# A change to a kernel

A Trainium2 kernel in Tile for eight cores. Each change is traced through the code before it is run; then its result is given, and at the end why.

## The inputs

From the reference program:

~~~python
D_MODEL = 1024
BATCH = 1
SEQ = 256
DEPTH = 2
CONV_DIM = D_MODEL // 2
CONV_WIDTH = 31
POOL_WINDOWS = (2, 4, 8, 16)
N_POOL_GROUPS = len(POOL_WINDOWS)
POOL_DIM = D_MODEL // 2
POOL_GROUP_DIM = POOL_DIM // N_POOL_GROUPS
POOL_GROUP_OUT = D_MODEL // N_POOL_GROUPS
IN_SPLITS = (CONV_DIM, 2 * CONV_DIM, 2 * CONV_DIM + POOL_DIM, 2 * CONV_DIM + POOL_DIM + D_MODEL)
IN_COLS = 2 * CONV_DIM + POOL_DIM + 2 * D_MODEL
D_FF = 2816
N_EXPERTS = 8
TOP_K = 2
D_FF_EXPERT = 3584
RMS_EPS = 1e-6
LN_EPS = 1e-5
kernel_name = "hybrid_conv_pool_gated_moe_trunk"
_drawn_inputs = setup_float32
def setup_float32(seed: int = 0) -> dict:
    key = jax.random.key(0)
    ks = iter(jax.random.split(key, 32))
    n_dense = (DEPTH + 1) // 2
    n_moe = DEPTH // 2
    f32 = jnp.float32
    def nrm(shape, scale):
        return jax.random.normal(next(ks), shape, f32) * scale
    def gain(shape):
        return 1.0 + 0.02 * jax.random.normal(next(ks), shape, f32)
    return {
        "x": nrm((BATCH, SEQ, D_MODEL), 1.0),
        "mix_norm": gain((DEPTH, D_MODEL)),
        "w_in": nrm((DEPTH, D_MODEL, IN_COLS), D_MODEL ** -0.5),
        "conv_dw": nrm((DEPTH, CONV_WIDTH, CONV_DIM), CONV_WIDTH ** -0.5),
        "conv_dw_b": nrm((DEPTH, CONV_DIM), 0.02),
        "conv_ln_g": gain((DEPTH, CONV_DIM)),
        "conv_ln_b": nrm((DEPTH, CONV_DIM), 0.02),
        "w_conv_out": nrm((DEPTH, CONV_DIM, D_MODEL), CONV_DIM ** -0.5),
        "w_pool": nrm((DEPTH, N_POOL_GROUPS, POOL_GROUP_DIM, POOL_GROUP_OUT), POOL_GROUP_DIM ** -0.5),
        "pool_scale": gain((DEPTH, D_MODEL)),
        "w_out": nrm((DEPTH, D_MODEL, D_MODEL), D_MODEL ** -0.5),
        "ffn_norm": gain((DEPTH, D_MODEL)),
        "dense_w_gate": nrm((n_dense, D_MODEL, D_FF), D_MODEL ** -0.5),
        "dense_w_up": nrm((n_dense, D_MODEL, D_FF), D_MODEL ** -0.5),
        "dense_w_down": nrm((n_dense, D_FF, D_MODEL), D_FF ** -0.5),
        "router_w": nrm((n_moe, D_MODEL, N_EXPERTS), D_MODEL ** -0.5),
        "moe_w_gate": nrm((n_moe, N_EXPERTS, D_MODEL, D_FF_EXPERT), D_MODEL ** -0.5),
        "moe_w_up": nrm((n_moe, N_EXPERTS, D_MODEL, D_FF_EXPERT), D_MODEL ** -0.5),
        "moe_w_down": nrm((n_moe, N_EXPERTS, D_FF_EXPERT, D_MODEL), D_FF_EXPERT ** -0.5),
        "final_norm": gain((D_MODEL,)),
    }
def setup_float32(seed=0):
    import zlib
    import numpy as np
    out = dict(_drawn_inputs(seed))
    spreads = {}
    factors = {}
    for name, (base, spread) in spreads.items():
        noise = np.random.default_rng([zlib.crc32(name.encode()), seed]).standard_normal(out[name].shape)
        drawn = base * np.exp(spread * noise) if base else spread * noise
        out[name] = __import__('jax').numpy.asarray(drawn.astype(out[name].dtype))
    for name, factor in factors.items():
        out[name] = (out[name] * factor).astype(out[name].dtype)
    return out
def setup_inputs():
    return {k: jnp.asarray(v).astype(jnp.bfloat16) for k, v in setup_float32(0).items()}
~~~

## The kernel

This version passes the check below. Parts that the changes do not touch are left out, as marked.

~~~python
import numpy as np
import ml_dtypes
from concourse import bass, mybir
BF = mybir.dt.bfloat16
F32 = mybir.dt.float32
I32 = mybir.dt.int32
AF = mybir.ActivationFunctionType
ALU = mybir.AluOpType
AX = mybir.AxisListType
T = 256
D = 1024
C = 96
FF = 3584
NFT = FF // 128
EIGHT = ("core_a", "core_b", "hbm")
GROUPS = [list(range(8))]
WINDOWS = (2, 4, 8, 16)
def input_shard_spec():
    return {
        "conv_dw": (None, None, EIGHT),
        "conv_dw_b": (None, EIGHT),
        "conv_ln_g": (None, EIGHT),
        "conv_ln_b": (None, EIGHT),
        "w_conv_out": (None, None, EIGHT),
        "w_pool": (None, ("core_a", "core_b"), None, "hbm"),
        "pool_scale": (None, EIGHT),
        "w_out": (None, None, EIGHT),
        "dense_w_gate": (None, None, EIGHT),
        "dense_w_up": (None, None, EIGHT),
        "dense_w_down": (None, EIGHT, None),
        "router_w": (None, EIGHT, None),
        "moe_w_gate": (None, EIGHT, None, None),
        "moe_w_up": (None, EIGHT, None, None),
        "moe_w_down": (None, EIGHT, None, None),
    }
CB = {}
CB_N = 0
def _tables():
    p = np.arange(128)
    blocks = [
        ("ident", np.eye(128)),
        ("utri", (p[:, None] <= p[None, :]).astype(np.float32)),
# ... lines 43 to 53 stand in the diff
    for n, a in blocks:
        boff[n] = (o, a.shape[1])
        o += a.shape[1]
    cb = np.concatenate([a for _, a in blocks], 1).astype(ml_dtypes.bfloat16)
    foff, o = {}, 0
    for n, a in fblocks:
        foff[n] = (o, a.shape[1])
# ... lines 61 to 67 stand in the diff
        d = t[None, :] - t[:, None]
# ... lines 69 to 75 stand in the diff
def kernel(tc, ins, outs):
    nc = tc.nc
    out = outs[0]
    cb_np, boff, cf_np, foff, pcb_np, pcf_np = _tables()
    cb_d = nc.inline_tensor(cb_np, name="cb_tab")
    cf_d = nc.inline_tensor(cf_np, name="cf_tab")
    pcb_d = nc.inline_tensor(pcb_np, name="pcb_tab")
    pcf_d = nc.inline_tensor(pcf_np, name="pcf_tab")
    pid = nc.partition_id()
    V, A, PE, G = nc.vector, nc.scalar, nc.tensor, nc.gpsimd
    ld = nc.sync
    A.preload_act_table_set("silu_and_others")
    from contextlib import ExitStack
    es = ExitStack()
    const = es.enter_context(tc.sbuf_pool(name="const", bufs=1))
    late = es.enter_context(tc.sbuf_pool(name="late", bufs=1))
    work = es.enter_context(tc.sbuf_pool(name="work", bufs=2))
    ps = es.enter_context(tc.psum_pool(name="ps", bufs=6))
    psa = es.enter_context(tc.psum_pool(name="psa", bufs=2))
    gu = es.enter_context(tc.sbuf_pool(name="gu", bufs=1))
    def pst(name="pt"):
        return ps.tile([128, 512], F32, name=name, tag="ps")
    def psb(name="pb"):
# ... lines 99 to 105 stand in the diff
        return cb[:, o:o + w]
    def Fc(n):
        o, w = foff[n]
        return cf[:, o:o + w]
    order = es.enter_context(tc.manual_schedule(engines={
        mybir.EngineType.PE, mybir.EngineType.DVE, mybir.EngineType.Activation, mybir.EngineType.SP}))
    early_cm = tc.sbuf_pool(name="early", bufs=1)
    early = early_cm.__enter__()
    def rsqrt(y, x, a):
        V.tensor_scalar(y.bitcast(I32), x.bitcast(I32), -0.5, float(0x5F375A86), ALU.mult, ALU.add)
        V.tensor_tensor(a, x, y, ALU.mult)
        V.tensor_tensor(a, a, y, ALU.mult)
        V.scalar_tensor_tensor(x, a, -10.0 / 3.0, a, ALU.add, ALU.mult)
        V.tensor_scalar(x, x, 0.375, 1.875, ALU.mult, ALU.add)
        V.tensor_tensor(y, y, x, ALU.mult)
    xt = early.tile([128, 3, D], BF, name="xt", tag="xt_wdd")
    for i in range(2):
        ld.dma_start(out=xt[:, i, :], in_=ins["x"][0, i * 128:(i + 1) * 128, :])
    A.dma_start(out=cb[:, 0:128], in_=cb_d[:, 0:128])
    xo = early.tile([128, 2, 128], BF, name="xo")
    rows = const.tile([16, 128], BF, name="rows")
    rowb = const.tile([24, 128], BF, name="rowb")
    dwr = const.tile([62, 128], BF, name="dwr")
    COL_MIX0, COL_MIX1, COL_FFN0, COL_FFN1 = 0, 8, 16, 24
    def dup(ap):
        return ap.unsqueeze(1).broadcast_to((ap.shape[0], 2, 64))
    A.dma_start(out=rows[:], in_=ins["mix_norm"][:, :].rearrange("l (k p) -> (l k) p", p=128))
    A.dma_start(out=dwr[:].rearrange("r (h c) -> r h c", h=2), in_=dup(ins["conv_dw"][:, :, :].rearrange("l k c -> (l k) c")))
    G.dma_start(out=rowb[0:16, :], in_=ins["ffn_norm"][:, :].rearrange("l (k p) -> (l k) p", p=128))
    G.dma_start(out=rowb[16:18, :], in_=ins["pool_scale"][:, :])
    for r, nm in ((18, "conv_dw_b"), (20, "conv_ln_g"), (22, "conv_ln_b")):
        G.dma_start(out=rowb[r:r + 2, :].rearrange("r (h c) -> r h c", h=2), in_=dup(ins[nm][:, :]))
    rw_b = const.tile([128, 8], BF, name="rw_b")
    G.dma_start(out=rw_b[:], in_=ins["router_w"][0, :, :])
    vf = const.tile([128, 40], F32, name="vf")
    dwf = const.tile([128, 62], F32, name="dwf")
    wi = ins["w_in"]
    def load_win1(pool):
        w = pool.tile([128, 8, 512], BF, name="win1", tag="win")
        wl = wi[1].rearrange("(k p) c -> p k c", p=128)
        for kk in (0, 4):
            k4 = slice(kk, kk + 4)
# ... lines 148 to 153 left out
    def load_win(l, pool):
        w = pool.tile([128, 8, 512], BF, name=f"win{l}", tag="win")
# ... lines 156 to 162 left out
    def load_rest(l, pool):
        wp = pool.tile([128, 128], BF, name=f"wp{l}")
        q(wp[:], ins["w_pool"][l, 0, :, :], 64)
        wc = pool.tile([64, 8, 128], BF, name=f"wc{l}")
        q(wc[:], ins["w_conv_out"][l].rearrange("(r p) c -> p r c", p=64), 256)
        wo = pool.tile([128, 8, 128], BF, name=f"wo{l}")
        q(wo[:], ins["w_out"][l].rearrange("(p k) c -> p k c", k=8), 256)
        return wp, wc, wo
    win = [load_win(0, early), None]
    queue = []
    def q(dst, src, kb):
        queue.append((dst, src, kb))
    def burst(inst, kb):
        first = inst
        while queue and kb > 0:
            d, sr, n = queue.pop(0)
            i = ld.dma_start(out=d, in_=sr)
            kb -= n
            if first is not None:
                tc.add_manual_dep(i.ins, first.ins.name, mybir.DependencyInfo(
                    mybir.DependencyClass.Sync, mybir.DependencyReason.DATA), reason="paced weight stream")
                first = None
    ld.dma_start(out=xo[:], in_=ins["x"][0, :, bass.ds(pid * 128, 128)].rearrange("(i p) c -> p i c", p=128))
    ld.dma_start(out=cb[:, 128:], in_=cb_d[:, 128:])
    ld.dma_start(out=pcf[:], in_=pcf_d[bass.ds(pid, 1), :, :].rearrange("a p f -> (a p) f"))
    ld.dma_start(out=pcb[:], in_=pcb_d[bass.ds(pid, 1), :, :].rearrange("a p f -> (a p) f"))
    ld.dma_start(out=cf[:], in_=cf_d[:, :])
    rest = [load_rest(0, early), None]
    wdg = early.tile([128, 8, 352], BF, name="wdg")
    for kk in range(0, 8, 2):
        q(wdg[:, kk:kk + 2, :], ins["dense_w_gate"][0].rearrange("(k p) c -> p k c", p=128)[:, kk:kk + 2, :], 176)
    STt = late.tile([128, 8, 4], F32, name="st")
    ST = [STt, STt]
    Yt = late.tile([64, 8, 2, 128], BF, name="y")
    Y = [Yt, Yt]
    Mt = late.tile([128, 8, T], BF, name="m")
    M = [Mt, Mt]
    Lp = Mt
    Xa = late.tile([128, 8, T], BF, name="x")
    Xb = Xa
    SSa = late.tile([128, 8, 2], F32, name="ss")
    SSb = SSa
    XT = Xa[:].rearrange("p r (i f) -> p r i f", i=2)
    LG = late.tile([128, 8, 18], F32, name="lg")
    cc_cm = tc.collective(replica_groups=GROUPS, sems=13,
                          shared_outs=[t[:] for t in (STt, Yt, Mt, Xa, SSa, LG)])
    cc = cc_cm.__enter__()
    sem_i = [0]
    def bcast(dst, src, pat, kind="repeat", **kw):
        s = cc.sems[sem_i[0]]
# ... lines 213 to 218 stand in the diff
    pw = psb("pw")
    PE.transpose(pw[:, 0:62], dwr[:], B("ident")[0:62, 0:62])
    V.tensor_scalar(dwf[:], pw[:, 0:62], 0.5, None, ALU.mult)
    hT = early.tile([128, 8, T], BF, name="hT", tag="hT")
    ss0 = work.tile([128, 2], F32, name="ss0", bufs=1)
    hx_t = early.tile([128, 8, 352], BF, name="hx", tag="hx_wdu")
    hx = hx_t[:].rearrange("p k f -> p (k f)")[:, 0:D]
    for i in range(2):
        A.activation(hx, xt[:, i, :], AF.Square, accum_out=ss0[:, i:i + 1])
    for k in range(8):
        pt = psb()
        for i in range(2):
            PE.transpose(pt[:, i * 128:(i + 1) * 128], xt[:, i, k * 128:(k + 1) * 128], B("ident"))
        V.tensor_scalar(hT[:, k, :], pt[:, 0:T], vf[:, k:k + 1], None, ALU.mult)
    wdu = early.tile([128, 8, 352], BF, name="wdu", tag="hx_wdu")
    for kk in range(0, 8, 2):
        q(wdu[:, kk:kk + 2, :], ins["dense_w_up"][0].rearrange("(k p) c -> p k c", p=128)[:, kk:kk + 2, :], 176)
    wdd = early.tile([128, 3, D], BF, name="wdd", tag="xt_wdd")
    for m in range(2):
        q(wdd[:, m, :], ins["dense_w_down"][0, m * 128:(m + 1) * 128, :], 256)
# ... lines 239 to 249 stand in the diff
            t = gu.tile([128, 8, 512], BF, name=f"{nm}{j}", tag=f"{nm}{j}")
            src = ins[nm][0, 0].rearrange("(k p) c -> p k c", p=128)
            for kk in range(8):
                q(t[:, kk, :], src[:, kk, j * 512:(j + 1) * 512], 128)
            lst.append(t)
# ... lines 255 to 261 stand in the diff
        PE.transpose(pv[:, 0:24], rowb[:], B("ident")[0:24, 0:24])
        V.tensor_copy(vf[:, 16:40], pv[:, 0:24])
    def prep_c():
        pt = psb("pxo")
        for i in range(2):
            PE.transpose(pt[:, i * 128:(i + 1) * 128], xo[:, i, :], B("ident"))
        V.tensor_copy(xres[:], pt[:, 0:T])
# ... lines 269 to 275 stand in the diff
            dgs[l] = late.tile([128, 31, 128], BF, name="diag", tag="diag")
        for k in ks:
            s1 = dwf[:, l * 31 + k:l * 31 + k + 1]
            if eng is A:
                A.activation(dgs[l][:, k, :], B("ident"), AF.Copy, scale=s1)
            else:
                eng.tensor_scalar(dgs[l][:, k, :], B("ident"), s1, None, ALU.mult)
    o375 = const.tile([128, 128], F32, name="o375")
    G.memset(o375[:], 1.0)
    u2 = late.tile([128, 286], BF, name="u2", tag="u2")
    V.memset(u2[0:64, 0:30], 0.0)
    burst(None, 1150)
    def get_rstd(SS, fill=()):
        rr = work.tile([128, 8], F32, name="rr")
        if SS is None:
            ss = ss0[:]
        else:
            V.tensor_reduce(rr[:, 0:2], SS[:].rearrange("p r f -> p f r"), AX.X, ALU.add)
            ss = rr[:, 0:2]
        V.tensor_scalar(rr[:, 2:4], ss, 1.0 / D, 1e-6, ALU.mult, ALU.add)
        rt = work.tile([128, 2], F32, name="rt")
        rsqrt(rt[:], rr[:, 2:4], rr[:, 4:6])
        dr = work.tile([128, 2, 128], F32, name="dr", tag="f", bufs=5)
        pr = pst("pr")
        for i in range(2):
            V.tensor_scalar(dr[:, i, :], B("ident"), rt[:, i:i + 1], None, ALU.mult)
            PE.matmul(pr[:, i * 128:(i + 1) * 128], o375[:], dr[:, i, :], start=True, stop=True)
        rbc = work.tile([128, T], F32, name="rbc", bufs=1)
        A.activation(rbc[:], pr[:, 0:T], AF.Copy)
        return rbc, rt
    def mixer(l, X, SS):
        w = win[l]
        wp, wc, wo = rest[l]
        pab = pst("pab")
        for k in range(8):
            PE.matmul(pab[:, 0:T], w[:, k, 0:128], X[:, k, :], start=k == 0, stop=k == 7)
        if l == 0:
            diag(0, range(22, 31), G)
            diag(0, range(13, 22), A)
            diag(0, range(0, 6), V)
        rbc_t, rtok = get_rstd(SS)
        rbc = rbc_t[:]
        if l == 0:
            diag(0, range(6, 13), V)
        src = work.tile([128, T], F32, name="sab", tag="f", bufs=5)
        V.tensor_tensor(src[:], pab[:, 0:T], rbc, ALU.mult)
        th = work.tile([64, T], F32, name="th", tag="f", bufs=5)
        A.activation(th[:], src[64:128, 0:T], AF.Tanh, scale=0.5)
        V.scalar_tensor_tensor(u2[0:64, 30:286], th[:], 1.0, src[0:64, 0:T], ALU.add, ALU.mult)
        A.activation(u2[64:128, 0:158], u2[0:64, 128:286], AF.Copy)
        if l == 0:
            prep_b()
        dwb = vf[:, 34 + l:35 + l]
        def p_proj():
            pp = pst("pp")
            for i in range(2):
                for k in range(8):
                    PE.matmul(pp[:, i * 128:(i + 1) * 128], X[:, k, i * 128:(i + 1) * 128], w[:, k, 128:256],
                              start=k == 0, stop=k == 7)
            return pp
        def gates():
            pg = pst("pg")
            for q in range(2):
                for k in range(8):
                    PE.matmul(pg[:, q * T:(q + 1) * T], w[:, k, 256 + 128 * q:384 + 128 * q], X[:, k, :],
                              start=k == 0, stop=k == 7)
            return pg
        pp = p_proj()
        pg = gates() if l else None
        pk = work.tile([128, 2, 128], BF, name="pk", tag="h", bufs=6)
        sg = work.tile([128, 512], F32, name="sg", bufs=1)
        def gate_scale():
            for q in range(2):
                V.tensor_tensor(sg[:, q * T:(q + 1) * T], pg[:, q * T:(q + 1) * T], rbc, ALU.mult)
            A.activation(sg[:], sg[:], AF.Tanh, scale=0.5)
        pc = pst("pc")
        for k in range(31):
            PE.matmul(pc[:, 0:128], dgs[l][:, k, :], u2[:, k:k + 128], start=k == 0, stop=k == 30)
        for i in range(2):
            A.activation(pk[:, i, :], pp[:, i * 128:(i + 1) * 128], AF.Copy, scale=rtok[:, i:i + 1])
        if l:
            gate_scale()
        v16 = work.tile([128, 128], BF, name="v16", bufs=1)
        A.activation(v16[:], pc[:, 0:128], AF.Identity, bias=dwb)
        sq = work.tile([128, 128], BF, name="vsq", bufs=1)
        V.tensor_tensor(sq[:], v16[:], v16[:], ALU.mult)
        p2 = pst("p2")
        PE.matmul(p2[:, 0:2], v16[:], B("hsel"), start=True, stop=True)
        PE.matmul(p2[:, 2:4], sq[:], B("hsel"), start=True, stop=True)
        sts = work.tile([128, 4], F32, name="sts")
        ev = V.tensor_copy(sts[:], p2[:, 0:4])
        bcast(ST[l][:], sts[:], "R p f -> S p R f")
        burst(ev, (1300, 1300)[l])
        pvt = psa.tile([128, 1024], BF, name="pvt", tag="psa")
# ... lines 370 to 375 stand in the diff
        dts = work.tile([128, T], BF, name="dts", tag="h", bufs=6)
        A.activation(dts[:], pd[:, 0:T], AF.Copy)
        py = pst("py")
        PE.matmul(py[:, 0:T], wp[:], dts[:], start=True, stop=True)
        if l == 0:
            prep_c()
        S4 = work.tile([128, 16], F32, name="S4", bufs=1)
        V.tensor_reduce(S4[:, 0:4], ST[l][:].rearrange("p r f -> p f r"), AX.X, ALU.add)
        mu, va, rs, sa = S4[:, 0:2], S4[:, 4:6], S4[:, 6:8], S4[:, 8:10]
        V.scalar_tensor_tensor(va, mu, -1.0, mu, ALU.mult, ALU.mult)
        V.tensor_tensor(va, S4[:, 2:4], va, ALU.add)
        V.tensor_scalar(va, va, 0.0, 1e-5, ALU.max, ALU.add)
        rsqrt(rs, va, sa)
        zt = work.tile([128, 128], BF, name="zt", bufs=1)
        for h in range(2):
            V.tensor_scalar(zt[:, 64 * h:64 * h + 64], pvt[:, 64 * h:64 * h + 64], S4[:, h:h + 1], S4[:, 6 + h:7 + h],
                            ALU.subtract, ALU.mult)
        pz = psb("pz")
        PE.transpose(pz[:, 0:128], zt[:], B("ident"))
        ys = work.tile([128, 128], BF, name="ys", bufs=1)
# ... lines 396 to 401 stand in the diff
        tp = work.tile([128, T], F32, name="tp", bufs=1)
        V.scalar_tensor_tensor(tp[:], py[:, 0:T], vf[:, 32 + l:33 + l], sg[:, T:2 * T], ALU.mult, ALU.mult)
        pyc = pst("pyc")
        for r in range(8):
            PE.matmul(pyc[:, 0:T], wc[:, r, :], Y[l][:, r, :, :], start=r == 0, stop=r == 7)
        m1 = work.tile([128, T], F32, name="m1", tag="f", bufs=5)
        V.tensor_tensor(m1[:], pyc[:, 0:T], sg[:, 0:T], ALU.mult)
        ms = work.tile([128, T], BF, name="ms", tag="h", bufs=6)
# ... lines 410 to 415 stand in the diff
        for r in range(8):
            PE.matmul(px[:, 0:T], wo[:, r, :], M[l][:, r, :], start=r == 0, stop=r == 7)
        return px
    def send_x(delta, xold, g, X, SS, nm, kb):
        xrg = work.tile([128, T], F32, name="xrg", tag="f", bufs=5)
        V.tensor_scalar(xrg[:], xold[:], g, None, ALU.mult)
        xg = work.tile([128, T], BF, name="xg", tag="h", bufs=6)
        V.scalar_tensor_tensor(xg[:], delta, g, xrg[:], ALU.mult, ALU.add)
        bcast(X[:], xg[:], "R p f -> S p R f")
        xnew = const.tile([128, T], F32, name=nm, tag="xres", bufs=2)
        V.tensor_tensor(xnew[:], delta, xold[:], ALU.add)
        sq = work.tile([128, T], BF, name="sq", tag="h", bufs=6)
        A.activation(sq[:], xnew[:], AF.Square)
        p1 = pst("p1")
        for i in range(2):
            PE.matmul(p1[:, i:i + 1], sq[:, i * 128:(i + 1) * 128], B("ones")[:, 0:1], start=True, stop=True)
        s1 = work.tile([128, 2], F32, name="s1")
# ... lines 433 to 438 stand in the diff
    act = early.tile([128, 3, T], BF, name="act")
    diag(1, range(12, 24), V)
    pgu = []
    for m in range(3):
        n = 128 if m < 2 else 96
        pgt = pst("pgt")
        pgu.append(pgt)
        for k in range(8):
            PE.matmul(pgt[0:n, 0:T], wdg[:, k, m * 128:m * 128 + n], Xa[:, k, :], start=k == 0, stop=k == 7)
        for k in range(8):
            PE.matmul(pgt[0:n, T:2 * T], wdu[:, k, m * 128:m * 128 + n], Xa[:, k, :], start=k == 0, stop=k == 7)
        if m == 0:
            rbc, _ = get_rstd(SSa)
    for m in range(3):
        n = 128 if m < 2 else 96
        pgt = pgu[m]
        gt = work.tile([128, T], F32, name="gt", tag="f", bufs=5)
        V.tensor_tensor(gt[0:n], pgt[0:n, 0:T], rbc[0:n], ALU.mult)
        A.activation(gt[0:n], gt[0:n], AF.Silu)
        ut = work.tile([128, T], F32, name="ut", tag="f", bufs=5)
        V.tensor_tensor(ut[0:n], pgt[0:n, T:2 * T], rbc[0:n], ALU.mult)
        V.tensor_tensor(act[0:n, m, :], gt[0:n], ut[0:n], ALU.mult)
    diag(1, range(24, 31), V)
    Pt = early.tile([128, 8, T], BF, name="ptl", tag="hT")
    for qq in range(4):
        pd = pst("pdn")
        for s in range(2):
            d = 2 * qq + s
            for m in range(3):
                n = 128 if m < 2 else 96
                PE.matmul(pd[:, s * T:(s + 1) * T], wdd[0:n, m, d * 128:(d + 1) * 128], act[0:n, m, :],
                          start=m == 0, stop=m == 2)
        if qq % 2:
            ev = A.activation(Pt[:, 2 * qq:2 * qq + 2, :], pd[:], AF.Copy)
        else:
# ... lines 474 to 483 stand in the diff
    src = ins["moe_w_down"][0, 0].rearrange("(k p) c -> p k c", p=128)
    late_dn = [(4, "moe_w_gate0"), (5, "moe_w_up0"), (6, "moe_w_gate1")]
    for j in range(4):
        wd_t[j] = dn.tile([128, 4, D], BF, name=f"wdn{j}")
    def load_dn(js, h):
        for j in js:
            for kk in range(4):
# ... lines 491 to 515 stand in the diff
    V.tensor_reduce(L[:], LG[:].rearrange("p r f -> p f r"), AX.X, ALU.add)
# ... lines 517 to 571 stand in the diff
            wd_t[j] = t[:].rearrange("p (a b) f -> p a (b f)", a=4)
# ... lines 573 to 601 stand in the diff
            for k in range(8):
                PE.matmul(pm[:, 0:C], wg_t[j][:, k, o:o + 128], hg[:, k, :], start=k == 0, stop=k == 7)
            for k in range(8):
                PE.matmul(pm[:, C:2 * C], wu_t[j][:, k, o:o + 128], hg[:, k, :], start=k == 0, stop=k == 7)
# ... lines 606 to 665 stand in the diff
~~~

## The check

Each version is built for the chip and then run in the instruction-level simulator with its race detector on. The run must end, and the outputs must be finite and agree with the reference within bounds. A version can fail by a data race, a semaphore race, a deadlock, NaN or inf, wrong values, a read of memory that it has not written, or a refusal by the build. The simulator fills memory that was never written with NaN and refuses most reads of bytes that still belong to an earlier tile. Tile gives a tile its slot at its first write; tiles of one tag take their slots in the order in which the code first writes them, while other ready work may be reordered; a deadlock over slots is found when the kernel is built. The race detector takes semaphore waits and drains, with what follows from them, as order. Queue order serves between TensorE's matmuls and transposes, except in the row-tile case below; on another engine it does not order a compute instruction's write after an earlier compute instruction's read, whatever the distance. It also counts as data races, when nothing orders them, two engines on one PSUM bank and 32-partition quadrant, reads included; two matmuls from different row tiles of one tiling mode into one bank and quadrant; and two Pool instructions in which different Q7 cores both read or both write the same 16 partitions, the cores being counted from each operand's start partition. A wait on an engine's compute instruction covers its earlier compute instructions. Most reads of SBUF or PSUM bytes last written under another tensor's name are refused, padding included.

## Change 1, to the kernel above

~~~diff
--- before.py
+++ after.py
@@ -43,11 +43,11 @@
         ("hsel", (p[:, None] // 64 == np.arange(2)[None, :]) / 512.0),
         ("ones", np.ones((128, 2))),
         ("onesq", np.ones((128, 128))),
-        ("fsel", (p[:, None] % 16 == np.arange(32)[None, :]).astype(np.float32)),
+        ("fsel", np.concatenate([(p[:, None] % 16 + 16 * i == np.arange(32)[None, :]) for i in range(2)], 1)),
         ("iota", np.broadcast_to(np.where(np.arange(1, 289) <= 256, np.arange(1, 289), 0)[None, :], (128, 288))),
     ]
     fblocks = [
-        ("pair", ((p[:, None] // 64 == p[None, :] // 64) & (p[:, None] % 32 == p[None, :] % 32)) / 1024.0),
+        ("pair", (p[:, None] % 32 == p[None, :] % 32) / 1024.0),
         ("onesf", np.ones((128, 1))),
     ]
     boff, o = {}, 0
@@ -61,7 +61,7 @@
         o += a.shape[1]
     cf = np.concatenate([a for _, a in fblocks], 1).astype(np.float32)
     t = np.arange(256)
-    pcb = np.zeros((8, 128, 384 + 32), np.float32)
+    pcb = np.zeros((8, 128, 384), np.float32)
     pcf = np.zeros((8, 128, 16), np.float32)
     for c in range(8):
         w = WINDOWS[c // 2]
@@ -69,7 +69,6 @@
         band = ((d >= 0) & (d < w)) / np.minimum(t + 1, w)[None, :] - (d == 0)
         pcb[c, :, 0:256] = band[0:128, :]
         pcb[c, :, 256:384] = band[128:, 128:]
-        pcb[c, :, 384:400] = p[:, None] == 16 * c + np.arange(16)[None, :]
         pcf[c, :, c] = 1.0
         pcf[c, :, 8:8 + c] = 1.0
     return cb, boff, cf, foff, pcb.astype(ml_dtypes.bfloat16), pcf
@@ -99,7 +98,7 @@
         return ps.tile([128, 1024], BF, name=name, tag="ps")
     cb = const.tile([128, cb_np.shape[1]], BF, name="cb")
     cf = const.tile([128, cf_np.shape[1]], F32, name="cf")
-    pcb = const.tile([128, 416], BF, name="pcb")
+    pcb = const.tile([128, 384], BF, name="pcb")
     pcf = const.tile([128, 16], F32, name="pcf")
     def B(n):
         o, w = boff[n]
@@ -213,6 +212,13 @@
         sem_i[0] += 1
         inc = cc.remote_dma_broadcast_einops(dst, src, remote_sem=s, **{kind: pat}, **kw)
         cc.wait_inc(s, inc, acquire=[dst])
+    wsrc = const.tile([128, 256], BF, name="wsrc")
+    V.memset(wsrc[:], 1.0)
+    pwarm = psa.tile([128, 512], F32, name="pwarm", tag="psa")
+    def warm(n):
+        for _ in range(n):
+            PE.matmul(pwarm[:, 0:256], wsrc[:, 0:128], wsrc[:], start=True, stop=True)
+    warm(14)
     pv = psb("pv")
     PE.transpose(pv[:, 0:16], rows[:], B("ident")[0:16, 0:16])
     V.tensor_copy(vf[:, 0:16], pv[:, 0:16])
@@ -239,11 +245,10 @@
     q(wdd[0:96, 2, :], ins["dense_w_down"][0, 256:352, :], 192)
     win[1] = load_win1(late)
     rest[1] = load_rest(1, late)
-    gfin = const.tile([128, 512], BF, name="gfin")
+    gfin = const.tile([128, 256], BF, name="gfin")
     for j in range(4):
-        hh = j % 2
         q(gfin[32 * j:32 * j + 32, :],
-          ins["final_norm"][hh * 512:(hh + 1) * 512].rearrange("(o c) -> o c", o=1).broadcast_to((32, 512)), 32)
+          ins["final_norm"][j * 256:(j + 1) * 256].rearrange("(o c) -> o c", o=1).broadcast_to((32, 256)), 32)
     wg_t, wu_t = [], []
     for j in range(7):
         for nm, lst in (("moe_w_gate", wg_t), ("moe_w_up", wu_t)):
@@ -255,7 +260,6 @@
     xres = const.tile([128, T], F32, name="xres0", tag="xres", bufs=2)
     gown = const.tile([128, 3], F32, name="gown")
     gtmp = const.tile([128, 8], F32, name="gtmp")
-    rwg = const.tile([128, 8], F32, name="rwg")
     g_mix1, g_ffn0, g_ffn1 = gown[:, 0:1], gown[:, 1:2], gown[:, 2:3]
     def prep_b():
         pv = psb("pv")
@@ -269,7 +273,6 @@
         for n, c0 in ((0, COL_MIX1), (1, COL_FFN0), (2, COL_FFN1)):
             V.tensor_tensor(gtmp[:], vf[:, c0:c0 + 8], pcf[:, 0:8], ALU.mult)
             V.tensor_reduce(gown[:, n:n + 1], gtmp[:], AX.X, ALU.add)
-        V.tensor_scalar(rwg[:], rw_b[:], g_ffn1, None, ALU.mult)
     dgs = {}
     def diag(l, ks, eng):
         if l not in dgs:
@@ -370,6 +373,8 @@
         PE.transpose(pvt[:, 0:128], v16[:], B("ident"))
         if l == 0:
             pg = gates()
+        else:
+            warm(12)
         pd = pst("pd")
         PE.matmul(pd[:, 0:256], pk[:, 0, :], pcb[:, 0:256], start=True, stop=False)
         PE.matmul(pd[:, 128:256], pk[:, 1, :], pcb[:, 256:384], start=False, stop=True)
@@ -396,6 +401,7 @@
         ev = A.activation(ys[:], pz[:, 0:128], AF.Silu, scale=vf[:, 36 + l:37 + l], bias=vf[:, 38 + l:39 + l])
         bcast(Y[l][:], ys[:], "R (h c) t -> S c R h t", sizes=dict(h=2))
         burst(ev, (900, 900)[l])
+        warm(12)
         if l == 0:
             gate_scale()
         V.tensor_scalar(sg[:], sg[:], 0.5, 0.5, ALU.mult, ALU.add)
@@ -410,6 +416,7 @@
         ev = V.tensor_tensor(ms[:], m1[:], tp[:], ALU.add)
         bcast(M[l][:], ms[:], "R (a k) t -> S (R a) k t", sizes=dict(k=8))
         burst(ev, (800, 800)[l])
+        warm(12)
         if l == 0:
             diag(1, range(0, 12), V)
         px = pst("px")
@@ -433,6 +440,7 @@
         ev = V.tensor_copy(s1[:], p1[:, 0:2])
         bcast(SS[:], s1[:], "R p f -> S p R f")
         burst(ev, kb)
+        warm(10)
         return xnew
     px = mixer(0, hT, None)
     xres1 = send_x(px[:, 0:T], xres, g_ffn0, Xa, SSa, "xres1", 2000)
@@ -474,10 +482,13 @@
             V.tensor_copy(Pt[:, 2 * qq:2 * qq + 2, :], pd[:])
     bcast(Lp[:], Pt[:], "R p S f -> S p R f", kind="rearrange")
     burst(ev, 800)
+    warm(12)
     pl = pst("pl")
     for r in range(8):
         PE.matmul(pl[:, 0:T], B("ident"), Lp[:, r, :], start=r == 0, stop=r == 7)
     xres2 = send_x(pl[:, 0:T], xres1, g_mix1, Xb, SSb, "xres2", 1500)
+    xres2g = const.tile([128, T], F32, name="xres2g")
+    G.tensor_scalar(xres2g[:], xres2[:], g_ffn1, None, ALU.mult)
     early_cm.__exit__(None, None, None)
     dn = es.enter_context(tc.sbuf_pool(name="dn", bufs=1, reuse_waits="tile"))
     wd_t = [None] * 7
@@ -491,25 +502,48 @@
                 q(wd_t[j][:, kk, h * 512:h * 512 + 512], src[:, 4 * j + kk, h * 512:h * 512 + 512], 128)
     load_dn(range(4), 0)
     px = mixer(1, Xb, SSb)
+    xg = work.tile([128, T], F32, name="xgf", tag="f", bufs=5)
+    V.scalar_tensor_tensor(xg[:], px[:, 0:T], g_ffn1, xres2g[:], ALU.mult, ALU.add)
+    xhi = work.tile([128, T], BF, name="xhi", tag="h", bufs=6)
+    A.activation(xhi[:], xg[:], AF.Copy)
     x32 = const.tile([128, T], F32, name="xres3", tag="xres", bufs=2)
     V.tensor_tensor(x32[:], px[:, 0:T], xres2[:], ALU.add)
-    xbf = work.tile([128, T], BF, name="xbf", tag="h", bufs=6)
-    A.activation(xbf[:], x32[:], AF.Copy)
+    xlo = work.tile([128, T], BF, name="xlo", tag="h", bufs=6)
+    V.tensor_tensor(xlo[:], xg[:], xhi[:], ALU.subtract)
+    sq32 = work.tile([128, T], BF, name="sqb", tag="h", bufs=6)
+    A.activation(sq32[:], x32[:], AF.Square)
     ptx = psb("ptx")
     for i in range(2):
-        PE.transpose(ptx[:, i * 128:(i + 1) * 128], xbf[:, i * 128:(i + 1) * 128], B("ident"))
-    xts = work.tile([128, 2, 128], BF, name="xts", tag="h", bufs=6)
-    V.tensor_copy(xts[:], ptx[:, 0:256].rearrange("p (i f) -> p i f", i=2))
-    sq32 = work.tile([128, T], F32, name="sq32", tag="f", bufs=5)
-    A.activation(sq32[:], x32[:], AF.Square)
+        PE.transpose(ptx[:, i * 128:(i + 1) * 128], xhi[:, i * 128:(i + 1) * 128], B("ident"))
     plg = pst("plg")
     for i in range(2):
-        PE.matmul(plg[:, i * 9:i * 9 + 8], x32[:, i * 128:(i + 1) * 128], rwg[:], start=True, stop=True)
-        PE.matmul(plg[:, i * 9 + 8:i * 9 + 9], sq32[:, i * 128:(i + 1) * 128], Fc("onesf"), start=True, stop=True)
+        ti = slice(i * 128, (i + 1) * 128)
+        PE.matmul(plg[:, i * 9:i * 9 + 8], xhi[:, ti], rw_b[:], start=True, stop=False)
+        PE.matmul(plg[:, i * 9:i * 9 + 8], xlo[:, ti], rw_b[:], start=False, stop=True)
+    for i in range(2):
+        PE.matmul(plg[:, i * 9 + 8:i * 9 + 9], sq32[:, i * 128:(i + 1) * 128], B("ones")[:, 0:1], start=True, stop=True)
     lgs = work.tile([128, 18], F32, name="lgs")
     ev = V.tensor_copy(lgs[:], plg[:, 0:18])
     bcast(LG[:], lgs[:], "R p f -> S p R f")
+    xts = work.tile([128, 2, 128], BF, name="xts", tag="h", bufs=6)
+    A.activation(xts[:], ptx[:, 0:256].rearrange("p (i f) -> p i f", i=2), AF.Copy)
     bcast(XT, xts[:], "R p i f -> S p R i f")
+    g1 = late.tile([128, 8, 512], BF, name="g1", tag="win")
+    part = g1[:, 0:4, :].rearrange("p (h i) f -> p h i f", h=2)
+    pext = g1[:, 4:8, :].rearrange("p (h i) f -> p h i f", h=2)
+    xbp = work.tile([128, 2, 128], BF, name="xbp", tag="h", bufs=6)
+    A.activation(xbp[:].rearrange("f i (s p) -> f s i p", s=8), x32[:].rearrange("f (s i p) -> f s i p", s=8, i=2), AF.Copy)
+    pxu = psb("pxu")
+    for i in range(2):
+        PE.transpose(pxu[:, i * 128:(i + 1) * 128], xbp[:, i, :], B("ident"))
+    xtu = work.tile([128, 2, 128], BF, name="xtu", tag="h", bufs=6)
+    A.activation(xtu[:], pxu[:, 0:256].rearrange("p (i f) -> p i f", i=2), AF.Copy)
+    for h in range(2):
+        for i in range(2):
+            G.tensor_tensor(pext[:, h, i, :].rearrange("p (r f) -> p r f", r=4),
+                            xtu[:, i, :].unsqueeze(1).broadcast_to((128, 4, 128)),
+                            pcf[:, 4 * h:4 * h + 4].unsqueeze(2).broadcast_to((128, 4, 128)), ALU.mult)
+    warm(24)
     cc_cm.__exit__(None, None, None)
     burst(ev, 1 << 20)
     L = work.tile([128, 18], F32, name="L", bufs=1)
@@ -517,55 +551,38 @@
     L3 = L[:].rearrange("p (i e) -> p i e", i=2)
     rt = const.tile([128, 2], F32, name="rtm")
     rx = work.tile([128, 4], F32, name="rx4")
+    lo = work.tile([128, 2], F32, name="lo")
+    t8 = work.tile([128, 2, 8], F32, name="t8")
+    rank = work.tile([128, 2], F32, name="rank")
+    for i in range(2):
+        V.scalar_tensor_tensor(t8[:, i, :], L3[:, i, 0:8], 1.0, pcf[:, 0:8], ALU.mult, ALU.mult, accum_out=lo[:, i:i + 1])
     V.tensor_scalar(rx[:, 0:2], L3[:, :, 8], 1.0 / D, 1e-6, ALU.mult, ALU.add)
-    rsqrt(rt[:], rx[:, 0:2], rx[:, 2:4])
-    m8 = work.tile([128, 2, 8], F32, name="m8", bufs=1)
-    for i in range(2):
-        V.max(m8[:, i, :], L3[:, i, 0:8])
-    oh = pcf[:, 0:8].unsqueeze(1).broadcast_to((128, 2, 8))
-    bef = pcf[:, 8:16].unsqueeze(1).broadcast_to((128, 2, 8))
-    t8 = work.tile([128, 2, 8], F32, name="t8")
-    lo = work.tile([128, 2], F32, name="lo")
-    V.tensor_tensor(t8[:], L3[:, :, 0:8], oh, ALU.mult)
-    V.tensor_reduce(lo[:], t8[:], AX.X, ALU.add)
-    lob = lo[:].unsqueeze(2).broadcast_to((128, 2, 8))
-    gt8 = work.tile([128, 2, 8], F32, name="gt8")
-    V.tensor_tensor(gt8[:], L3[:, :, 0:8], lob, ALU.is_gt)
-    V.tensor_tensor(t8[:], L3[:, :, 0:8], lob, ALU.is_equal)
-    V.tensor_tensor(t8[:], t8[:], bef, ALU.mult)
-    V.tensor_tensor(t8[:], t8[:], gt8[:], ALU.add)
-    rank = work.tile([128, 2], F32, name="rank")
-    V.tensor_reduce(rank[:], t8[:], AX.X, ALU.add)
-    mk = const.tile([128, 2], F32, name="mk")
-    V.tensor_scalar(mk[:], rank[:], 1.5, None, ALU.is_lt)
+    for i in range(2):
+        V.scalar_tensor_tensor(t8[:, i, :], L3[:, i, 0:8], lo[:, i:i + 1], pcf[:, 8:16], ALU.is_equal, ALU.mult)
+    for i in range(2):
+        V.scalar_tensor_tensor(t8[:, i, :], L3[:, i, 0:8], lo[:, i:i + 1], t8[:, i, :], ALU.is_gt, ALU.add,
+                               accum_out=rank[:, i:i + 1])
     mkb = work.tile([128, 2], BF, name="mkb")
-    V.tensor_copy(mkb[:], mk[:])
+    V.tensor_scalar(mkb[:], rank[:], 1.5, None, ALU.is_lt)
     ppos = pst("ppos")
     PE.matmul(ppos[:, 0:2], B("utri"), mkb[:], start=True, stop=False)
     PE.matmul(ppos[:, 1:2], B("onesq"), mkb[:, 0:1], start=False, stop=True)
+    rsqrt(rt[:], rx[:, 0:2], rx[:, 2:4])
+    mr = const.tile([128, 2], F32, name="mr")
+    V.scalar_tensor_tensor(mr[:], rank[:], 1.5, rt[:], ALU.is_lt, ALU.mult)
     pos = const.tile([128, 2], F32, name="pos")
     V.tensor_copy(pos[:], ppos[:, 0:2])
-    wcb = const.tile([128, 2], F32, name="wcb")
-    dl = work.tile([128, 2], F32, name="dl")
-    V.tensor_tensor(dl[:], lo[:], m8[:, :, 0], ALU.subtract)
-    V.tensor_tensor(wcb[:], lo[:], m8[:, :, 1], ALU.subtract)
-    V.tensor_tensor(dl[:], dl[:], wcb[:], ALU.add)
-    V.tensor_tensor(dl[:], dl[:], rt[:], ALU.mult)
-    A.activation(wcb[:], dl[:], AF.Tanh, scale=0.5)
-    V.tensor_scalar(wcb[:], wcb[:], 0.5, 0.5, ALU.mult, ALU.add)
-    V.tensor_tensor(wcb[:], wcb[:], mk[:], ALU.mult)
-    g1 = late.tile([128, 8, 512], BF, name="g1", tag="win")
-    g1v = g1[:].rearrange("p k f -> p (k f)")
-    hk = g1v[:, 0:2048].rearrange("p (i k f) -> p i k f", i=2, k=8)
-    part = g1v[:, 2048:4096].rearrange("p (i f) -> p i f", i=2)
-    A.activation(hk[:, 0], XT[:, :, 0, :], AF.Copy, scale=rt[:, 0:1])
-    G.tensor_scalar(hk[:, 1], XT[:, :, 1, :], rt[:, 1:2], None, ALU.mult)
     g2 = late.tile([128, 31, 128], BF, name="g2", tag="diag")
     g2v = g2[:].rearrange("p k f -> p (k f)")
     am = g2v[:, 0:NFT * C].rearrange("p (m c) -> p m c", m=NFT)
     ye = g2v[:, NFT * C:NFT * C + D]
-    hg_t = late.tile([128, 8, C], BF, name="hg")
-    hg = hg_t[:]
+    yo_t = late.tile([128, 512], BF, name="yo")
+    yo = yo_t
+    hgs = [late.tile([128, 4, C], BF, name=f"hg{q}") for q in range(2)]
+    class HG:
+        def __getitem__(self, ix):
+            return hgs[ix[1] // 4][:, ix[1] % 4, :]
+    hg = HG()
     def load_late_dn():
         for j, tg in late_dn:
             t = gu.tile([128, 8, 512], BF, name=f"wdn{j}", tag=tg)
@@ -573,29 +590,45 @@
         load_dn((4, 5, 6), 0)
         load_dn(range(7), 1)
         burst(None, 1 << 20)
+    wcb = const.tile([128, 2], F32, name="wcb")
+    def combine_weight():
+        m8 = work.tile([128, 2, 8], F32, name="m8", bufs=1)
+        for i in range(2):
+            V.max(m8[:, i, :], L3[:, i, 0:8])
+        dl = work.tile([128, 2], F32, name="dl")
+        V.tensor_tensor(dl[:], lo[:], m8[:, :, 0], ALU.subtract)
+        V.tensor_tensor(wcb[:], lo[:], m8[:, :, 1], ALU.subtract)
+        V.tensor_tensor(dl[:], dl[:], wcb[:], ALU.add)
+        V.tensor_tensor(dl[:], dl[:], rt[:], ALU.mult)
+        A.activation(wcb[:], dl[:], AF.Tanh, scale=0.5)
+        V.tensor_scalar(wcb[:], wcb[:], 0.5, 0.5, ALU.mult, ALU.add)
+        V.scalar_tensor_tensor(wcb[:], rank[:], 1.5, wcb[:], ALU.is_lt, ALU.mult)
     def moe_pass(base, first):
         S = work.tile([128, 2, C], BF, name="S", tag="h", bufs=6)
         for i in range(2):
-            V.tensor_scalar(S[:, i, :], B("iota")[:, base:base + C], pos[:, i:i + 1], mk[:, i:i + 1],
+            V.tensor_scalar(S[:, i, :], B("iota")[:, base:base + C], pos[:, i:i + 1], mr[:, i:i + 1],
                             ALU.is_equal, ALU.mult)
         for q in range(2):
             ph = pst("ph")
             for k in range(4):
                 for i in range(2):
-                    PE.matmul(ph[:, k * C:(k + 1) * C], hk[:, i, 4 * q + k, :], S[:, i, :], start=i == 0, stop=i == 1)
-            for k in range(4):
-                g = vf[:, COL_FFN1 + 4 * q + k:COL_FFN1 + 4 * q + k + 1]
-                if k % 2:
-                    A.activation(hg[:, 4 * q + k, :], ph[:, k * C:(k + 1) * C], AF.Copy, scale=g)
-                else:
-                    V.tensor_scalar(hg[:, 4 * q + k, :], ph[:, k * C:(k + 1) * C], g, None, ALU.mult)
+                    PE.matmul(ph[:, k * C:(k + 1) * C], XT[:, 4 * q + k, i, :], S[:, i, :], start=i == 0, stop=i == 1)
+            if q:
+                A.activation(hgs[q][:], ph[:, 0:4 * C].rearrange("p (k c) -> p k c", k=4), AF.Copy)
+            else:
+                V.tensor_copy(hgs[q][:], ph[:, 0:4 * C].rearrange("p (k c) -> p k c", k=4))
         Sw = work.tile([128, 2, C], BF, name="Sw", tag="h", bufs=6)
         pp = psb("pP")
-        P = work.tile([128, 2, 128], BF, name="P", tag="h", bufs=6)
-        for i in range(2):
-            V.tensor_scalar(Sw[:, i, :], S[:, i, :], wcb[:, i:i + 1], None, ALU.mult)
-            PE.transpose(pp[0:C, i * 128:(i + 1) * 128], Sw[:, i, :], B("ident"))
-        V.tensor_copy(P[0:C], pp[0:C, 0:256].rearrange("p (i f) -> p i f", i=2))
+        P = work.tile([128, 2, 128], BF, name="P", bufs=1)
+        def scatter_matrix():
+            if first:
+                combine_weight()
+            for i in range(2):
+                V.tensor_scalar(Sw[:, i, :], B("iota")[:, base:base + C], pos[:, i:i + 1], wcb[:, i:i + 1],
+                                ALU.is_equal, ALU.mult)
+                PE.transpose(pp[0:C, i * 128:(i + 1) * 128], Sw[:, i, :], B("ident"))
+            V.tensor_copy(P[0:C].rearrange("c i (s p) -> c i s p", s=8),
+                          pp[0:C, 0:256].rearrange("c (s i p) -> c i s p", s=8, i=2))
         for m in range(NFT):
             j, o = m // 4, (m % 4) * 128
             pm = pst("pm")
@@ -606,60 +639,57 @@
             sm = work.tile([128, C], F32, name="sm")
             A.activation(sm[:], pm[:, 0:C], AF.Silu)
             V.tensor_tensor(am[:, m, :], sm[:], pm[:, C:2 * C], ALU.mult)
+            if m == 2:
+                scatter_matrix()
             if first and m == 8:
                 load_late_dn()
+        return P
+    P_main = moe_pass(0, True)
+    LFt = gu.tile([128, 8, 512], BF, name="lf", tag="moe_w_up1")
+    LF = [LFt[:, 2 * h:2 * h + 2, :] for h in range(2)]
+    OF = gu.tile([128, 8, 256], BF, name="of", tag="moe_w_gate2")
+    A.preload_act_table_set("sqrt_and_others")
+    epsf = const.tile([128, 1], F32, name="epsf")
+    V.memset(epsf[:], 1e-6)
+    with tc.collective(replica_groups=GROUPS, sems=3, shared_outs=[LFt[:], OF[:]]) as c2:
+        pf = pst("pf")
         for h in range(2):
             hs = slice(512 * h, 512 * h + 512)
             pe = psa.tile([128, 512], F32, name="pe", tag="psa")
+            pscs = [pst("psc") for _ in range(2)]
+            for i in range(2):
+                PE.matmul(pscs[i][:], B("ident"), pext[:, h, i, :], start=True, stop=False)
             for m in range(NFT):
                 PE.matmul(pe[0:C, :], am[:, m, :], wd_t[m // 4][:, m % 4, hs], start=m == 0, stop=m == NFT - 1)
-            if h:
-                A.activation(ye[0:C, hs], pe[0:C, :], AF.Copy)
-            else:
-                V.tensor_copy(ye[0:C, hs], pe[0:C, :])
+            V.tensor_copy(ye[0:C, hs.start:hs.start + 256], pe[0:C, 0:256])
+            A.activation(yo[0:C, h * 256:h * 256 + 256], pe[0:C, 256:512], AF.Copy)
             for i in range(2):
-                psc = pst("psc")
-                PE.matmul(psc[:], P[0:C, i, :], ye[0:C, hs], start=True, stop=True)
-                if not first:
-                    V.tensor_tensor(part[:, i, hs], part[:, i, hs], psc[:], ALU.add)
-                elif i:
-                    A.activation(part[:, i, hs], psc[:], AF.Copy)
-                else:
-                    V.tensor_copy(part[:, i, hs], psc[:])
-    moe_pass(0, True)
-    LFt = gu.tile([128, 8, 512], BF, name="lf", tag="moe_w_up1")
-    LF = LFt[:].rearrange("p k f -> p (k f)")[:, 0:2 * D].rearrange("p (i f) -> p i f", i=2)
-    OF = gu.tile([128, 8, 512], BF, name="of", tag="moe_w_gate2")
-    with tc.collective(replica_groups=GROUPS, sems=2, shared_outs=[LFt[:], OF[:]]) as c2:
-        inc = c2.remote_dma_broadcast_einops(LF, part, remote_sem=c2.sems[0], rearrange="R (S p) t d -> S (R p) t d")
-        c2.wait_inc(c2.sems[0], inc, acquire=[LF])
-        pf = pst("pf")
-        for t in range(2):
-            for h in range(2):
-                j = 2 * t + h
-                q = slice(32 * j, 32 * j + 32)
-                PE.matmul(pf[q, :], pcb[:, 384:416], XT[:, 4 * h:4 * h + 4, t, :], start=True, stop=False,
-                          tile_position=(0, 32 * j))
-                PE.matmul(pf[q, :], B("fsel")[:, 0:32], LF[:, t, h * 512:(h + 1) * 512], start=False, stop=True,
-                          tile_position=(0, 32 * j))
-        sqf = work.tile([128, 512], BF, name="sqf", bufs=1)
+                PE.matmul(pscs[i][:, 0:256], P_main[0:C, i, :], ye[0:C, hs.start:hs.start + 256], start=False, stop=False)
+                PE.matmul(pscs[i][:, 256:512], P_main[0:C, i, :], yo[0:C, h * 256:h * 256 + 256], start=False, stop=True)
+            V.tensor_copy(part[:, h, 0, :], pscs[0][:])
+            A.activation(part[:, h, 1, :], pscs[1][:], AF.Copy)
+            inc = c2.remote_dma_broadcast_einops(LF[h], part[:, h], remote_sem=c2.sems[h], rearrange="R (S p) i d -> S (R p) i d")
+            c2.wait_inc(c2.sems[h], inc, acquire=[LF[h]])
+        for h in range(2):
+            for jj in range(2):
+                j = 2 * h + jj
+                gq = slice(32 * j, 32 * j + 32)
+                for i in range(2):
+                    PE.matmul(pf[gq, 0:256], B("fsel")[:, 32 * i:32 * i + 32], LF[h][:, i, jj * 256:(jj + 1) * 256],
+                              start=i == 0, stop=i == 1, tile_position=(0, 32 * j))
+        sqf = work.tile([128, 256], BF, name="sqf", bufs=1)
         sf = work.tile([128, 1], F32, name="sf")
-        A.activation(sqf[:], pf[:], AF.Square, accum_out=sf[:])
+        A.activation(sqf[:], pf[:, 0:256], AF.Square, accum_out=sf[:])
         pq = pst("pq")
         PE.matmul(pq[:, 0:1], Fc("pair"), sf[:], start=True, stop=True)
-        rf = work.tile([128, 1], F32, name="rf")
-        rx = work.tile([128, 4], F32, name="rx4")
-        V.tensor_scalar(rx[:, 0:1], pq[:, 0:1], 1e-6, None, ALU.add)
-        rsqrt(rf[:], rx[:, 0:1], rx[:, 1:2])
-        of = work.tile([128, 512], BF, name="ofs", bufs=1)
-        V.scalar_tensor_tensor(of[:], pf[:], rf[:], gfin[:], ALU.mult, ALU.mult)
-        inc = c2.remote_dma_broadcast_einops(OF[:], of[:], remote_sem=c2.sems[1], repeat="R p f -> S p R f")
-        c2.wait_inc(c2.sems[1], inc, acquire=[OF[:]])
-    for t in range(2):
-        for h in range(2):
-            j = 2 * t + h
-            eng = (nc.sync, nc.scalar)[h]
-            eng.dma_start(
-                out=out[0, t * 128:(t + 1) * 128, h * 512:(h + 1) * 512].rearrange("(r p) c -> p r c", p=16),
-                in_=OF[32 * j:32 * j + 16, :, :])
+        rf = work.tile([128, 2], F32, name="rf")
+        A.activation(rf[:, 0:1], pq[:, 0:1], AF.Sqrt, bias=epsf[:])
+        V.reciprocal(rf[:, 1:2], rf[:, 0:1])
+        of = work.tile([128, 256], BF, name="ofs", bufs=1)
+        V.scalar_tensor_tensor(of[:], pf[:, 0:256], rf[:, 1:2], gfin[:], ALU.mult, ALU.mult)
+        inc = c2.remote_dma_broadcast_einops(OF[:], of[:], remote_sem=c2.sems[2], repeat="R p f -> S p R f")
+        c2.wait_inc(c2.sems[2], inc, acquire=[OF[:]])
+    for g in range(4):
+        eng = (nc.sync, nc.scalar)[g % 2]
+        eng.dma_start(out=out[0].rearrange("(r q) (g c) -> g q r c", r=8, g=4)[g], in_=OF[32 * g:32 * g + 32, :, :])
     es.close()
~~~

### Trace

1. Hunks in order.
- Tables: `fsel` 32→64 columns, `pair` now groups by p%32, `pcb` 416→384, its selector removed.
- `wsrc`, `pwarm` (tag `psa`, 2 slots) and `warm(n)` at eight sites.
- `gfin` 512→256 columns; `rwg` removed.
- `xres2g` on Pool; `xhi`, `xlo`, `sqb` (tag `h`) replace the fp32 router matmul; LG is now sent before XT.
- `g1` (tag `win`) moves up and is split into `part` and `pext`; `xbp`, `xtu` are new.
- Routing is fused with `accum_out`; `mr` replaces `mk`; `yo` and two `hg` tiles are new; `P` leaves tag `h`.
- The down projection moves inside `c2`, which has 3 semaphores; the final norm and output layout change.

2. Tables. `B("fsel")` has offset and width from `a.shape[1]`=64; the bool pieces join float blocks and are cast. `cb` takes its width from `cb_np`. `pcb` is 384 in both the table and the tile, and its readers use 0:256 and 256:384. The only reader of 384:416 is deleted.

3. Does `pwarm` block `psa`? It is first written by `warm(14)` and last by `warm(24)`, holding one slot throughout. `pvt` of mixer 0 takes the other and is last read by the `zt` operations; `pvt` of mixer 1 then needs a slot. Slots come from a free pool, so the released one serves. `pe` at h=0 and h=1 come after `warm(24)`. There is no cycle. `wsrc` is written whole by `V.memset(wsrc[:], 1.0)` before the first matmul. Nobody reads `pwarm`, and all its writes are TensorE full-array matmuls.

4. Router. `xg`=px·g+xres2·g, with `xres2g` from `G.tensor_scalar`, SBUF operands only. `xhi`+`xlo` keep nearly sixteen mantissa bits against the bf16 weights. In `plg`, columns 0:8 open and close, then 9:17, then the squares at 8 and 17. Does the second `start=True` destroy the first group? It clears the bank's bits, not data; the 0:8 group is already complete. The Trainium skill's PSUM page says exactly that bits, not data, are cleared.

5. Tag `xres`, 2 slots: xres0→0, xres1→1, xres2→0, x32→1. xres1 is last read by the second `send_x`, before x32. Tag `h` has 6 slots; its tiles from the router on are xhi, xlo, sqb, xts, xbp, xtu, S, Sw. Reusers need only earlier work on in-order engines or an earlier send, so no slot waits on a later instruction.

6. Semaphores. `bcast` calls: two mixers ×3=6, two `send_x` ×2=4, Lp 1, LG 1, XT 1: 13, equal to `sems=13`. In `c2`: `sems[h]` for h=0,1, and `sems[2]`: 3 of 3. Each has one transfer and one wait. XT still overwrites Xa after mixer 1 has exchanged M, which each core sends after its X reads feed the gates and pool.

7. `g1` shares tag `win` with win1, last read in mixer 1. Pool first writes `pext`; the old tile's release precedes it. Token t=32s+16i+p: `xbp` writes [f,i,16s+p] from x32's "f (s i p)". After the transpose, partition 16s+p holds that token. The product with `pcf[:,4h+r]` keeps only the core's own 128-feature block. All `pext` bytes are written for h,i in {0,1}, and its Pool operands all start at partition 0 in SBUF.

8. Routing. `lo` is the sum of logits times the one-hot. Equality times "before", plus greater-than, gives `rank` in fp32. `mr`=(rank<1.5)·rstd; unselected tokens repeat a `pos` but have factor 0. XT already carries the ffn gain, and S supplies rstd, so `hg` equals the normed input. `HG[:,k,:]` maps k=0..3 to tile 0, 4..7 to tile 1; both are written by the two `ph` copies. `wcb` is written in `combine_weight()` at m==2, before Sw reads it.

9. `P` is written from `pp` viewed "(s i p)", matching partition 16s+p. It has its own slot, read as `P_main[0:C]`; only 0:C is written or read. `Sw` is written before each transpose.

10. Down loop. `pscs[i]` opens with 512 columns of `pext`, then adds columns 0:256 and 256:512 without start. The columns' bits are set by the opening write, so they add. `pe` uses another bank, so its start flag does not touch them. Live `ps` tiles are two, plus another pair at h=1, within 6; `pf` is first written after the loop.

11. Do DVE and ACT collide on `pe`? `V.tensor_copy(... pe[0:C, 0:256])` and `A.activation(... pe[0:C, 256:512])` read one bank, and the Trainium skill counts read with read as a collision. They name the same tile, and Tile serializes same-bank accesses by two engines within a tensor. `yo` and `ye` are separate tiles. `pscs[0]` and `pscs[1]` are different banks.

12. Exchange. part[:,h] is [128,2,512], with S=8, p=16; LF[h] gets the same shape at LFt rows 2h:2h+2. LFt reuses wu_t[1], last read at m=7; OF reuses wg_t[2], last read at m=11; both precede `c2`. The late loads use gate0, up0 and gate1, so they do not collide. `c2` entry internals are not printed.

13. Tail. Row m=16i+p of `pf` quadrant j=2h+jj is token 32S+m, columns 256j. Each quadrant has its own two-matmul group over K=128. `pair` sums four quadrants over 1024. `epsf` is written before Sqrt reads it. `gfin` quadrant j holds gains 256j. OF[32g+q,r,c] goes to row 32r+q, column 256g+c, which matches the output view.

14. Space in bytes with 32-byte padding: const 8928, late 36672, work 16896, gu 114688, early 36096: 213280. The skill's figure is approximately 208 KiB, that is 212992. Unpadded, the small tiles shrink by about 780, giving about 212500, which fits. The version before totals 211872 padded. So growth is 1408 bytes, and the result depends on exact padding and limit, which the skill gives only approximately. `dn` takes 32768, less than early. This neither fits surely nor overflows surely.

15. Weighing. No ordering, semaphore, shape or value fault was found. The riskiest new access is the split read of `pe`, closed by both reads naming one tile. The open risk is the SBUF total, which would appear as a build refusal; the semantics of the fused `accum_out` come second. The forecast is a pass, with the space margin as the main doubt.

Verdict before the run: it passes the check (chance of passing: 64 in 100).

### Result

The version was refused by the build.

~~~text
ValueError: Not enough space for pool "early" with 35.25 kb per partition, max_allocated=0 in MemoryType.SB. There was 34.8125 kb per partition left
Pool allocated at kernel.py:132
~~~

## Trying a fix

Step 14 left this open. Its 36096 bytes for `early` are the message's 35.25 kb; 34.8125 kb, 35648 bytes, were left, so 448 are missing. `yo_t` adds 1024 to `late`. It is first written after `early` closes, so it can share `early`'s space through `dn`, which needs less.

~~~diff
--- before.py
+++ after.py
@@ -577,5 +577,5 @@
     am = g2v[:, 0:NFT * C].rearrange("p (m c) -> p m c", m=NFT)
     ye = g2v[:, NFT * C:NFT * C + D]
-    yo_t = late.tile([128, 512], BF, name="yo")
+    yo_t = dn.tile([128, 512], BF, name="yo")
     yo = yo_t
     hgs = [late.tile([128, 4, C], BF, name=f"hg{q}") for q in range(2)]
~~~

Moving `yo_t` takes 1024 bytes from `late`, so `early` has 36672 bytes for its 36096, 576 to spare. `dn` grows from 32768 to 33792, still below that. `yo` is written in the down projection, long after the tiles of `early` are last read, so the reuse waits cannot form a cycle. The main doubt is a second fault hidden by the space refusal, such as a slot wait on `psa`, or a race in the new code. Chance of passing: 75 in 100.

The patched version passed the check.

The run confirms that freeing 1024 bytes in `late` is enough, and that `yo` may share the space of `early`; the patched version was not run on a chip. The patch cures the overflow and gives up no buffer and no part of the change. The only new order is that `yo` must wait for the earlier tiles on its bytes. The two `hg` tiles, 1536 bytes together and also first written after `early` closes, were another place to mend.

## Why change 1 failed

The rule comes from the message: a pool must fit in what the open pools leave. The SBUF page gives only about 208 KiB usable.

Slots are padded to 32 bytes per partition. Step 14's sums for const, late, work and gu come to 177184, so the message implies a limit of 212832, which is 160 below 212992. Nothing printed explains those 160.

The padded net growth is:
- const +1024: `xres2g` 1024, `wsrc` 512, `epsf` 32 and 64 more in `cb`, less 512 in `gfin`, 64 in `pcb` and 32 for `rwg`.
- late +1024: `yo`; the two `hg` tiles equal the old `hg_t`.
- work -640: `P` leaves tag "h" for its own slot (+512), against `gt8` (-128), `sqf` (-512) and `ofs` (-512).

That is +1408. The passing kernel, at 211872, had 960 bytes spare, and that margin protected it before the change.

On a chip. The build refuses this version, so no program exists and nothing reaches a chip.

The trace in hindsight. Step 14 named the right risk but drew the wrong conclusion. Its pool sums recount correctly, and their padded total, 213280, already exceeds its own limit of 212992 by 288 bytes.

The step then offered an unpadded sum, "giving about 212500, which fits", and closed with "This neither fits surely nor overflows surely". The 32-byte padding is a stated property of SBUF slots, so the unpadded sum was not an alternative. Small tiles such as `rt`, `mkb`, `sf` and `epsf` each take 32 bytes per slot.

The step also put the old total at 211872 and the growth at 1408. Against 212992 only 1120 bytes were spare, so the growth could not fit even under the more generous figure.

Step 15 then forecast a pass and ranked the overflow as a margin doubt, although it was the only place whose own numbers showed a failure. The run of the patched version showed no second fault.

Step 1 has two slips that did not matter to the result. It puts `warm(n)` at eight sites, but the diff has seven calls. It says that LG is now sent before XT, but the version before already called `bcast(LG[:], ...)` first; what moved is the copy into `xts`, which now follows that send.

To carry over. When a change adds persistent tiles such as `xres2g`, `wsrc` and `yo` to a nearly full SBUF, sum the slots with their 32-byte padding and treat a padded total above the limit as a refusal. Do not let an unpadded sum reopen the question.
